# A change to a kernel

A Trainium2 kernel in Tile. Each change is traced through the code before it is run; then its result is given, and at the end why.

## The inputs

From the reference program:

~~~python
D_MODEL = 1024
BATCH = 1
SEQ = 512
DEPTH = 2
GRID_W = 64
CTX_LEN = 256
N_MIXERS = 2
GLA_HEADS = 4
GLA_DK = D_MODEL // 2
GLA_DV = D_MODEL
GLA_DK_HEAD = GLA_DK // GLA_HEADS
GLA_DV_HEAD = GLA_DV // GLA_HEADS
GLA_LOW_RANK = 16
GLA_GATE_NORM = 16.0
GLA_CHUNK = 64
ROPE_BASE = 10000.0
NA_HEADS = 16
NA_HEAD_DIM = D_MODEL // NA_HEADS
NA_KH = 8
NA_KW = 16
D_FF = 2816
CONV_W = 3
EPS = 1e-6
BLOCK = 128
MLA_HEADS = 8
MLA_NOPE = 64
MLA_ROPE = 32
MLA_V = 64
MLA_Q_RANK = 384
MLA_KV_RANK = 256
SB_HEADS = 8
SB_DIM = 64
RET_HEADS = 8
RET_DK = 64
RET_DV = 64
BRANCH_WIDTH = 512
N_BRANCH = 3
D_FF_2 = 4 * D_MODEL
IN_SIZES = (MLA_Q_RANK, MLA_KV_RANK, MLA_ROPE,
            SB_HEADS * SB_DIM, SB_HEADS * SB_DIM, SB_HEADS * SB_DIM,
            RET_HEADS * RET_DK, RET_HEADS * RET_DK, RET_HEADS * RET_DV, RET_HEADS * RET_DV,
            N_BRANCH * D_MODEL)
D_IN = sum(IN_SIZES)
_drawn_inputs = setup_inputs
def setup_inputs(seed=0):
    out = dict(first_inputs(seed))
    for name, value in second_inputs(seed + 1).items():
        if name != "x":
            out[name + "_2"] = value
    return out
def setup_inputs(seed=0):
    import zlib
    import numpy as np
    out = dict(_drawn_inputs(seed))
    spreads = {}
    factors = {'norm1_g': 4.853,
     'norm2_g': 4.669,
     'ffn_conv_b': 7.171,
     'gla_a_b': 4.37,
     'gla_norm_g': 8.0,
     'na_rpb': 8.0,
     'norm_mix_g_2': 2.799,
     'mla_q_norm_g_2': 8.0,
     'mla_kv_norm_g_2': 8.0,
     'ret_norm_g_2': 6.805,
     'final_norm_g_2': 8.12,
     'norm_mlp_g_2': 5.118}
    for name, (base, spread) in spreads.items():
        noise = np.random.default_rng([zlib.crc32(name.encode()), seed]).standard_normal(out[name].shape)
        drawn = base * np.exp(spread * noise) if base else spread * noise
        out[name] = __import__('jax').numpy.asarray(drawn.astype(out[name].dtype))
    for name, factor in factors.items():
        out[name] = (out[name] * factor).astype(out[name].dtype)
    return out
~~~

## The kernel

This version passes the check below. Parts that the changes do not touch are left out, as marked.

~~~python
from contextlib import ExitStack
import numpy as np
import concourse.bass as bass
import concourse.tile as tile
from concourse import mybir
F32 = mybir.dt.float32
F32R = mybir.dt.float32r
U32 = mybir.dt.uint32
I32 = mybir.dt.int32
AF = mybir.ActivationFunctionType
ALU = mybir.AluOpType
AX = mybir.AxisListType
PSUM = bass.MemoryType.PSUM
P = 128
NL = 512
NC = 256
NT = NL + NC
KD = 8
EPS = 1e-6
NEG = -1.0e30
VEC = {}
CON = {}
def _vec_layout():
    off = 0
    for name, n in (
        ("norm1_g", 16), ("norm2_g", 16), ("final_g", 8),
        ("conv_w", 2 * 3 * 22), ("conv_b", 2 * 22), ("gla_norm_g", 2),
        ("norm_mix_g", 16), ("mla_q_norm_g", 6), ("mla_kv_norm_g", 4),
# ... lines 29 to 34 left out
def _con_layout():
    off = 0
    for name, n in (
        ("ident", P), ("ones", P), ("invr", 1), ("invm", 1), ("sgr", 1), ("sgm", 1), ("pio2", 1),
# ... lines 39 to 42 left out
        off += n
    return off
NCON = _con_layout()
NCON0 = CON["uf"][0]
SEGS = (8, 7, 7)
T2 = 16
LEVELS = (64, 32, 16, 8, 4, 2, 1)
def _constants():
    i = np.arange(P)
    row, col = i[:, None], i[None, :]
    c = np.zeros((P, NCON), np.float32)
    def put(name, a):
        o, n = CON[name]
        c[:, o:o + n] = a
    put("ident", np.eye(P))
# ... lines 58 to 80 left out
    pos = np.where((i < 64)[:, None], (t // 64)[None, :], (t % 64)[None, :]).astype(np.float32)
# ... lines 82 to 84 left out
    r, cq = i // 16, i % 16
# ... lines 86 to 115 left out
def _lay_out(inp):
# ... lines 117 to 150 left out
    a2 = np.zeros((64, 512), np.float32)
# ... lines 152 to 156 left out
    for l in range(2):
        out[f"ffn_in{l}"] = _wt(g["ffn_w_in"][l], 8, P)
        wo = g["ffn_w_out"][l]
        c0 = 0
# ... lines 161 to 170 left out
    for l in range(2):
        w = g["w_in_2"][l]
        pe = w[:, 640:672]
        sw = np.concatenate([pe[:, 16:], pe[:, :16]], 1)
# ... lines 175 to 188 left out
class Net:
    def __init__(self, tc, io):
        self.tc, self.nc, self.io = tc, tc.nc, io
        self.tap = lambda name, ap: None
    def sb(self, pool, shape, tag, bufs=1, dt=F32):
        return pool.tile(list(shape), dt, tag=tag, bufs=bufs, name=tag)
    def s2(self):
        return self.ps.tile([P, 1024], F32, tag="s2", bufs=2, name="s2")
    def mm(self):
        return self.ps.tile([P, 512], F32, tag="mm", bufs=self.nmm, name="mm")
    def con(self, name):
        o, n = CON[name]
        if o >= NCON0:
            b, t = self.cst2
            return t[:, o - b:o - b + n]
        return self.cst[:, o:o + n]
# ... lines 205 to 210 left out
        o, _ = VEC[name]
        return self.vecs[:, o + j:o + j + n]
    def weight(self, src, n):
        nc = self.nc
        st = self.W.tile([P, 1024], F32, tag="wst", bufs=2, name="wst")
        nc.sync.dma_start(out=st[:, :n], in_=src)
        hi = self.W.tile([P, 1024], F32R, tag="whi", bufs=3, name="whi")
        lo = self.W.tile([P, 1024], F32R, tag="wlo", bufs=3, name="wlo")
        nc.scalar.activation(out=hi[:, :n], in_=st[:, :n], func=AF.Copy)
        nc.vector.tensor_tensor(out=lo[:, :n], in0=st[:, :n], in1=hi[:, :n].bitcast(F32), op=ALU.subtract)
        return hi, lo
    def split(self, hi, lo, src):
        self.nc.scalar.activation(out=hi, in_=src, func=AF.Copy)
        self.nc.vector.tensor_tensor(out=lo, in0=src, in1=hi.bitcast(F32), op=ALU.subtract)
    def mm3(self, outs, whi, wlo, xs, first, last):
        nc = self.nc
        for o, (xh, xl) in zip(outs, xs):
            nc.tensor.matmul(o, whi, xh, start=first, stop=False)
        for o, (xh, xl) in zip(outs, xs):
            nc.tensor.matmul(o, whi, xl, start=False, stop=False)
        for o, (xh, xl) in zip(outs, xs):
            nc.tensor.matmul(o, wlo, xh, start=False, stop=last)
    def setup(self, ctx):
        tc, nc, io = self.tc, self.nc, self.io
        ent = ctx.enter_context
        self.C = ent(tc.tile_pool(name="const", bufs=1))
        self.W = ent(tc.tile_pool(name="wts", bufs=1))
# ... lines 238 to 241 left out
    def rstd(self, out, acc, n, feats):
        nc = self.nc
        ps = self.mm() if n <= 512 else self.s2()
        for o in range(0, n, 512):
            e = min(n, o + 512)
            nc.tensor.matmul(ps[:, o:e], self.con("ones"), acc[:, o:e], start=True, stop=True)
        nc.scalar.activation(out=out[:, :n], in_=ps[:, :n], func=AF.Ln, scale=1.0 / feats, bias=self.eps)
        nc.scalar.activation(out=out[:, :n], in_=out[:, :n], func=AF.Exp, scale=-0.5)
    def ada(self, sg):
        nc, io = self.nc, self.io
        ps = self.mm()
        for kc in range(KD):
            for half in range(2):
                st = self.W.tile([P, 1024], F32, tag="wst", bufs=2, name="wst")
# ... lines 256 to 260 left out
        t = self.W.tile([P, 1024], F32, tag="wst", bufs=2, name="wst")
# ... lines 262 to 275 left out
        acc = self.sb(pool, [P, NT], *tags["acc"])
# ... lines 277 to 280 left out
                sq = self.sb(pool, [P, NT], *tags["sq"])
# ... lines 282 to 284 left out
    def modulate(self, pool, x, gs, sh, shoff, hh, hl, parts, tags, perm=False):
        nc = self.nc
        lo, hi = min(p[0] for p in parts), max(p[1] for p in parts)
        acc = self.sumsq(pool, x, KD, lo, hi, tags)
        rs = self.sb(pool, [P, NT], *tags["rs"])
        self.rstd(rs[:, lo:hi], acc[:, lo:hi], hi - lo, 1024)
        for j in range(KD):
            t = self.sb(pool, [P, NT], *tags["sq"])
# ... lines 293 to 308 left out
        nc, io = self.nc, self.io
# ... lines 310 to 320 left out
    def gla(self, x, hh, hl, y, pool):
        nc, io = self.nc, self.io
# ... lines 323 to 327 left out
        a2 = pool.tile([64, 512], F32, name="a2")
# ... lines 329 to 332 left out
        whi, wlo = self.weight(io["gla_a1"][0, 0], 512)
# ... lines 334 to 341 left out
        def proj(piece):
            whi, wlo = self.weight(io["gla_qkr"][piece, 0], 1024)
            pl, pc = self.mm(), self.mm()
            for k in range(KD):
                self.mm3([pl, pc[:, :NC]], whi[:, P * k:P * k + P], wlo[:, P * k:P * k + P], xs[k], k == 0, k == KD - 1)
            return pl, pc
        def chunks(t):
            return t.rearrange("p (n c) -> p n c", c=P)
        for h in range(4):
            qk = self.sb(pool, [P, 2, NT], "qk", 2)
# ... lines 352 to 390 left out
            for ln, hw in enumerate(LEVELS):
                nb = NT // (2 * hw)
                E = self.sb(pool, [P, 2, NT], "E", 3)
# ... lines 394 to 433 left out
            F = []
# ... lines 435 to 449 left out
                    nc.tensor.transpose(tp[:, n * P:n * P + P], f[:, 1, n * P:n * P + P], self.con("ident"))
# ... lines 451 to 496 left out
        nc, io = self.nc, self.io
        gate = self.mod[sg]
# ... lines 499 to 515 left out
    def ffn(self, l, x, hh, hl, sg, pool, parts):
        nc, io = self.nc, self.io
        lo, hi = min(p[0] for p in parts), max(p[1] for p in parts)
        mod = self.mod[sg]
        def proj(piece):
            outs = [self.mm() for _ in parts]
            whi, wlo = self.weight(io[f"ffn_in{l}"][piece, 0], 1024)
            for k in range(KD):
                self.mm3([o[:, :b - a] for o, (a, b, r) in zip(outs, parts)], whi[:, P * k:P * k + P],
                         wlo[:, P * k:P * k + P], [(hh[:, k, a:b], hl[:, k, a:b]) for a, b, r in parts],
                         k == 0, k == KD - 1)
            return outs
        c0 = 0
        for s, cnt in enumerate(SEGS):
            hid = []
            for n in range(c0, c0 + cnt):
                cv = self.sb(pool, [P, NT], "cv", 2)
                w0, w1, w2 = (self.vec("conv_w", 66 * l + 22 * i + n) for i in range(3))
                for o, (a, b, r) in zip(proj(n), parts):
                    nc.scalar.activation(out=cv[:, a:b], in_=o[:, :b - a], func=AF.Identity, scale=w1,
                                         bias=self.vec("conv_b", 22 * l + n))
# ... lines 537 to 549 left out
    def na(self, x, hh, hl, yh, yl, pool):
        nc, io = self.nc, self.io
# ... lines 552 to 557 left out
        for p in range(8):
# ... lines 559 to 573 left out
            if p % 2 == 0:
                v = self.sb(pool, [P, 6, 256], "v", 2)
                w2 = [self.weight(io["na_v"][p // 2, i], 1024) for i in range(2)]
                for n2 in range(3):
                    pv = self.mm()
                    for m in range(2):
                        n = 2 * n2 + m
                        for j in range(KD):
# ... lines 582 to 584 left out
                            xh, xl = hh[:, j, n * P:n * P + P], hl[:, j, n * P:n * P + P]
# ... lines 586 to 591 left out
            for e in range(2):
                h = 2 * p + e
                raw = self.sb(pool, [P, 8, 48], "rpb", 2)
                src = io["na_rpb"]
# ... lines 596 to 605 left out
                R = slice(64 * e, 64 * e + 64)
                for b in range(4):
# ... lines 608 to 613 left out
                    S = self.sb(pool, [P, 384], "S", 2)
                    m = self.sb(pool, [P, 4], "m", 4)
                    nc.vector.tensor_tensor_reduce(out=S[:, :w], in0=s[:, :w],
                                                   in1=bm[:, BO[b]:BO[b] + cnt].rearrange("p d i j -> p (d i j)"),
                                                   op0=ALU.add, op1=ALU.max, scale=1.0, scalar=-3.0e38,
                                                   accum_out=m[:, 0:1])
# ... lines 620 to 622 left out
                    pt = self.sb(pool, [P, 640], "P", 2)
                    nc.scalar.activation(out=pt[:, :w], in_=S[:, :w], func=AF.Exp, bias=m[:, 0:1], accum_out=m[:, 2:3])
                    nc.scalar.activation(out=pt[:, w:w + NC], in_=s[:, 512:768], func=AF.Exp, bias=m[:, 0:1],
                                         accum_out=m[:, 3:4])
                    nc.vector.tensor_tensor(out=m[:, 2:3], in0=m[:, 2:3], in1=m[:, 3:4], op=ALU.add)
                    nc.vector.reciprocal(out=m[:, 2:3], in_=m[:, 2:3])
                    nc.vector.tensor_scalar(out=pt[:, :w + NC], in0=pt[:, :w + NC], scalar1=m[:, 2:3], scalar2=None,
                                            op0=ALU.mult)
                    tp = self.s2()
                    for c in range(cnt + 2):
                        nc.tensor.transpose(tp[:, c * P:c * P + P], pt[:, c * P:c * P + P], self.con("ident"))
                    T = self.sb(pool, [P, 640], "T", 2)
                    if b % 2:
                        nc.scalar.activation(out=T[:, :w + NC], in_=tp[:, :w + NC], func=AF.Copy)
                    else:
                        nc.vector.tensor_copy(T[:, :w + NC], tp[:, :w + NC])
                    toks = [2 + c for c in range(k0, k1)] + [0, 1]
                    for i, n in enumerate(toks):
                        nc.tensor.matmul(po[R, b * P:b * P + P], v[:, n, P * (p % 2) + 64 * e:P * (p % 2) + 64 * e + 64],
                                         T[:, i * P:i * P + P], start=(i == 0), stop=(i == len(toks) - 1))
# ... lines 643 to 651 stand in the diff
        c2 = float(np.float32(round((2 * np.pi - c1) * 2 ** 19) / 2 ** 19))
# ... lines 653 to 660 stand in the diff
            nc.vector.tensor_scalar(out=n, in0=n, scalar1=magic, scalar2=None, op0=ALU.subtract)
            for c in (c1, c2, c3):
                nc.vector.scalar_tensor_tensor(out=a, in0=n, scalar=-c, in1=a, op0=ALU.mult, op1=ALU.add)
# ... lines 664 to 667 left out
            nc.scalar.activation(out=cs, in_=n, func=AF.Sin, scale=-1.0, bias=self.con("pio2"))
            nc.scalar.activation(out=sn, in_=a, func=AF.Sin)
            nc.vector.tensor_scalar(out=sn, in0=sn, scalar1=self.con("sg" + name), scalar2=None, op0=ALU.mult)
# ... lines 671 to 673 left out
        self.qt = keep.tile([P, NL], F32, name="qt")
        nc.vector.memset(self.qt[0:64], 1.0)
        nc.vector.tensor_copy(self.qt[64:96], cm[64:96])
        nc.vector.tensor_copy(self.qt[96:128], sm[96:128])
        self.kt = cm
# ... lines 679 to 685 stand in the diff
        nc.vector.tensor_copy(self.rc[:, 4, :], self.con("ident"))
        self.tri_sb_r, self.neg_sb_r, self.neg_mla_r, self.nones_r, self.ident_r = (self.rc[:, i, :] for i in range(5))
    def norm2(self, pool, x, gname, l, xh, xl):
        nc = self.nc
        acc = self.sb(pool, [P, NL], "acc", 1)
        for j in range(KD):
            g = self.vec(gname, 8 * l + j)
            nc.scalar.activation(out=xh[:, j, :], in_=x[:, j, :], func=AF.Copy, scale=g)
            nc.vector.scalar_tensor_tensor(out=xl[:, j, :], in0=x[:, j, :], scalar=g, in1=xh[:, j, :].bitcast(F32),
                                           op0=ALU.mult, op1=ALU.subtract)
# ... lines 696 to 702 stand in the diff
    def rstd_tok(self, out, acc, feats):
        nc = self.nc
        ps = self.mm()
        for n in range(4):
            nc.tensor.matmul(ps[:, n:n + 1], acc[:, n * P:n * P + P], self.con("ones")[:, 0:1], start=True, stop=True)
        nc.scalar.activation(out=out, in_=ps[:, 0:4], func=AF.Ln, scale=1.0 / feats, bias=self.eps)
        nc.scalar.activation(out=out, in_=out, func=AF.Exp, scale=-0.5)
    def fproj(self, src, xs, kc, col0=0, stride=P, m=P, w=None):
        nc = self.nc
        whi, wlo = w or self.weight(src, kc * stride)
        o = self.mm()
        for k in range(kc):
# ... lines 715 to 736 stand in the diff
                    pv = self.mm()
                    for m in range(2):
                        n = 2 * n2 + m
                        o = pv[:, 256 * m:256 * m + 256]
                        for k in range(KD):
                            wh, wl = w2[k // 4]
                            ws = slice(256 * (k % 4), 256 * (k % 4) + 256)
                            a, b = xh[:, k, n * P:n * P + P], xl[:, k, n * P:n * P + P]
                            nc.tensor.matmul(o, a, wh[:, ws], start=(k == 0), stop=False)
                            nc.tensor.matmul(o, a, wl[:, ws], start=False, stop=False)
# ... lines 747 to 797 stand in the diff
            for k in range(2):
                a, b = ckv[k][0][:, n * P:n * P + P], ckv[k][1][:, n * P:n * P + P]
                nc.tensor.matmul(o, a, wv[0][:, k * 512:k * 512 + 512], start=(k == 0), stop=False)
                nc.tensor.matmul(o, a, wv[1][:, k * 512:k * 512 + 512], start=False, stop=False)
                nc.tensor.matmul(o, b, wv[0][:, k * 512:k * 512 + 512], start=False, stop=(k == 1))
# ... lines 803 to 939 stand in the diff
                vh = rv[half][:, n, :].rearrange("p (h e) -> p h e", e=64)
                mu = self.sb(pool, [P, 4, 1], "mu", 2)
# ... lines 942 to 1007 stand in the diff
        rsb = self.sb(pool, [P, NL], "rsb", 1)
        self.rstd(rsb, acc, NL, 1024)
        xs = [(xh[:, k, :], xl[:, k, :]) for k in range(KD)]
        for s in range(4):
            hid = []
            for n in range(8):
                o = self.fproj(io[f"w_up{l}"][8 * s + n, 0], xs, KD)
                t = self.sb(pool, [P, NL], "t2", T2)
                nc.vector.scalar_tensor_tensor(out=t, in0=o, scalar=0.0, in1=rsb, op0=ALU.max, op1=ALU.mult)
                yh = self.sb(pool, [P, NL], "y", self.ny, F32R)
                yl = self.sb(pool, [P, NL], "y", self.ny, F32R)
                nc.gpsimd.tensor_tensor(out=t, in0=t, in1=t, op=ALU.mult)
                self.split(yh, yl, t)
                hid.append((yh, yl))
            for n in range(KD):
                o = self.fproj(io[f"w_dn{l}"][n, s], hid, KD)
                nc.vector.tensor_tensor(out=x[:, n, :], in0=x[:, n, :], in1=o, op=ALU.add)
class _Shift:
    def __init__(self, ap, off):
        self.ap, self.off = ap, off
    def __getitem__(self, key):
        return self.ap[key[0], slice(key[1].start - self.off, key[1].stop - self.off)]
def emit(tc, io):
    nc = tc.nc
    net = Net(tc, io)
    with ExitStack() as top:
        net.setup(top)
        LATP, CTXP = (NC, NT, 0), (0, NC, 1)
        with ExitStack() as b1:
            pool = lambda n: tc.tile_pool(name=n, bufs=1)
            net.nmm = 4
            net.ps = b1.enter_context(tc.tile_pool(name="psum1", bufs=1, space=PSUM))
            H = b1.enter_context(pool("H"))
            hh = H.tile([P, KD, NT], F32R, name="hh")
            hl = H.tile([P, KD, NT], F32R, name="hl")
            with ExitStack() as g:
                XY = g.enter_context(pool("XY"))
                with ExitStack() as gg:
                    G = gg.enter_context(tc.tile_pool(name="G", bufs=1))
# ... lines 1047 to 1058 left out
            with ExitStack() as f:
# ... lines 1060 to 1065 left out
                with pool("F0") as F:
                    gs = net.gains(2, 0, "norm2_g", 0)
                    net.modulate(F, x, gs, net.mod[1], 8, hh, hl, [CTXP, LATP],
                                 dict(acc=("acc", 1), rs=("rs", 1), sq=("cv", 2), hu=("hu", 2)))
                    net.ffn(0, x, hh, hl, 2, F, [LATP, CTXP])
                with pool("N") as N:
# ... lines 1072 to 1074 left out
                    net.modulate(N, x, gs, net.mod[3], 8, hh, hl, [CTXP, LATP],
                                 dict(acc=("k", 2), rs=("v", 2), sq=("T", 2), hu=("P", 2)), perm=True)
# ... lines 1077 to 1079 left out
                X = top.enter_context(tc.tile_pool(name="x2", bufs=1, side="right"))
                x2 = X.tile([P, KD, NL], F32, name="x2")
                with pool("F1") as F:
                    gs = net.gains(5, 0, "norm2_g", 1)
                    net.modulate(F, x, gs, net.mod[4], 8, hh, hl, [LATP],
                                 dict(acc=("acc", 1), rs=("rs", 1), sq=("cv", 2), hu=("hu", 2)))
                    net.ffn(1, x, hh, hl, 5, F, [LATP])
                    acc = net.sumsq(F, x, KD, NC, NT, dict(acc=("acc", 1), sq=("cv", 2)))
                    rs = net.sb(F, [P, NT], "rs", 1)
                    net.rstd(rs[:, NC:NT], acc[:, NC:NT], NL, 1024)
                    for j in range(KD):
# ... lines 1091 to 1108 stand in the diff
            G = b2.enter_context(tc.tile_pool(name="fin", bufs=1))
            acc = net.sb(G, [P, NL], "acc", 1)
            for j in range(KD):
                if j == 0:
                    nc.scalar.activation(out=acc, in_=x2[:, j, :], func=AF.Square)
                else:
                    sq = net.sb(G, [P, NL], "t2", T2)
                    nc.scalar.activation(out=sq, in_=x2[:, j, :], func=AF.Square)
                    nc.vector.tensor_tensor(out=acc, in0=acc, in1=sq, op=ALU.add)
            rs = net.sb(G, [P, NL], "rsb", 1)
            net.rstd(rs, acc, NL, 1024)
            for j in range(KD):
                o = net.sb(G, [P, NL], "t2", T2)
                nc.vector.scalar_tensor_tensor(out=o, in0=x2[:, j, :], scalar=net.vec("final_norm_g", j), in1=rs,
                                               op0=ALU.mult, op1=ALU.mult)
                nc.sync.dma_start(out=io["out"][:, j, :], in_=o)
def kernel(**inputs):
    import concourse.bacc as bacc
    from concourse.bass_utils import run_bass_kernel_spmd
    nc = bacc.Bacc("TRN2", target_bir_lowering=False, num_devices=1)
    arrays = _lay_out(inputs)
    io = {}
    for name, a in arrays.items():
        io[name] = nc.dram_tensor(name, a.shape, mybir.dt.from_np(a.dtype), kind="ExternalInput").ap()
    io["out"] = nc.dram_tensor("out", (P, KD, NL), F32, kind="ExternalOutput").ap()
# ... lines 1134 to 1138 left out
~~~

## The check

Each version is built for the chip and then run in the instruction-level simulator with its race detector on. The run must end, and the outputs must be finite and agree with the reference within bounds. A version can fail by a data race, a semaphore race, a deadlock, NaN or inf, wrong values, a read of memory that it has not written, or a refusal by the build. The simulator fills memory that was never written with NaN and refuses most reads of bytes that still belong to an earlier tile. Tile gives a tile its slot at its first write; tiles of one tag take their slots in the order in which the code first writes them, while other ready work may be reordered; a deadlock over slots is found when the kernel is built.

## Change 1, to the kernel above

~~~diff
--- before.py
+++ after.py
@@ -643,9 +643,9 @@
             self.split(yh[:, p, :], yl[:, p, :], po)
     def tables(self, keep, pool):
         nc, io = self.nc, self.io
-        pos = self.sb(pool, [P, NL], "t2", T2, I32)
+        pos = self.sb(pool, [P, NL], "ta", 8, I32)
         nc.scalar.dma_start(out=pos, in_=io["pos"].to_broadcast([P, NL]))
-        pf = self.sb(pool, [P, NL], "t2", T2)
+        pf = self.sb(pool, [P, NL], "ta", 8)
         nc.vector.tensor_copy(pf, pos)
         magic = 12582912.0
         c1 = 6.28125
@@ -653,8 +653,8 @@
         c3 = float(np.float32(2 * np.pi - c1 - c2))
         out = []
         for name in ("r", "m"):
-            a = self.sb(pool, [P, NL], "t2", T2)
-            n = self.sb(pool, [P, NL], "t2", T2)
+            a = self.sb(pool, [P, NL], "ta", 8)
+            n = self.sb(pool, [P, NL], "ta", 8)
             nc.vector.tensor_scalar(out=a, in0=pf, scalar1=self.con("inv" + name), scalar2=None, op0=ALU.mult)
             nc.vector.tensor_scalar(out=n, in0=a, scalar1=float(np.float32(1 / (2 * np.pi))), scalar2=magic,
                                     op0=ALU.mult, op1=ALU.add)
@@ -679,7 +679,7 @@
         nc.vector.tensor_copy(self.kt[0:64], sm[0:64])
         self.load_con(keep, "mask_sb", "blk64")
         o = CON["tri_sb"][0]
-        st = self.sb(pool, [P, NL], "t2", T2)
+        st = self.sb(pool, [P, NL], "ta", 8)
         nc.scalar.dma_start(out=st, in_=io["con"][:, o:o + 4 * P])
         self.rc = keep.tile([P, 5, P], F32R, name="rc")
         nc.vector.tensor_copy(self.rc[:, 0:4, :], st.rearrange("p (n q) -> p n q", q=P))
@@ -696,7 +696,7 @@
             if j == 0:
                 nc.scalar.activation(out=acc, in_=x[:, j, :], func=AF.Square)
             else:
-                sq = self.sb(pool, [P, NL], "t2", T2)
+                sq = self.sb(pool, [P, NL], "sq", 2)
                 nc.scalar.activation(out=sq, in_=x[:, j, :], func=AF.Square)
                 nc.gpsimd.tensor_tensor(out=acc, in0=acc, in1=sq, op=ALU.add)
         return acc
@@ -715,22 +715,29 @@
             c = slice(k * stride + col0, k * stride + col0 + m)
             self.mm3([o[:m]], whi[:, c], wlo[:, c], [xs[k]], k == 0, k == kc - 1)
         return o
-    def mix(self, l, x, xh, xl, pool):
+    def mix(self, l, x, xd, xh, xl, pool):
         nc, io = self.nc, self.io
-        def t2(dt=F32):
-            return self.sb(pool, [P, NL], "t2", T2, dt)
         acc = self.norm2(pool, x, "norm_mix_g", l, xh, xl)
         rsb = self.sb(pool, [P, NL], "rsb", 1)
         self.rstd(rsb, acc, NL, 1024)
         rst = self.sb(pool, [P, 4], "rst", 1)
         self.rstd_tok(rst, acc, 1024)
+        for j in range(KD):
+            nc.gpsimd.dma_start(out=xd[:, j, :], in_=x[:, j, :])
+        tag = lambda name, n, dt=F32: self.sb(pool, [P, NL], name, n, dt)
+        tf = lambda dt=F32: tag("tf", 4, dt)
+        ta = lambda dt=F32: tag("ta", 8, dt)
+        th = lambda: tag("th", 8, F32R)
+        ty = lambda: tag("ty", 10, F32R)
+        ma = lambda: self.ps.tile([P, NL], F32, tag="ma", bufs=4, name="ma")
+        yps = lambda: self.ps.tile([P, NL], F32, tag="yp", bufs=1, name="yp")
         xs = [(xh[:, k, :], xl[:, k, :]) for k in range(KD)]
         def proj(piece):
             return self.fproj(io[f"w_in{l}"][piece, 0], xs, KD)
         def vproj(i):
             vs = []
             for half in range(2):
-                v = self.sb(pool, [P, 4, 256], "v", 3)
+                v = self.sb(pool, [P, 4, 256], "v", 4)
                 vs.append(v)
                 w2 = [self.weight(io[f"w_v{l}"][2 * i + half, j], 1024) for j in range(2)]
                 for n2 in range(2):
@@ -747,51 +754,60 @@
                             nc.tensor.matmul(o, b, wh[:, ws], start=False, stop=(k == KD - 1))
                         nc.scalar.activation(out=v[:, n, :], in_=o, func=AF.Copy, scale=rst[:, n:n + 1])
             return vs
-        cqh, cql = [], []
-        stats = []
-        for lo, hi, gname, feats in ((0, 3, "mla_q_norm_g", 384), (3, 5, "mla_kv_norm_g", 256)):
-            a2 = self.sb(pool, [P, NL], "t2", T2)
+        def scaled(out, ps, sc=None):
+            if sc is None:
+                nc.vector.tensor_tensor(out=out, in0=ps, in1=rsb, op=ALU.mult)
+            else:
+                nc.vector.scalar_tensor_tensor(out=out, in0=ps, scalar=sc, in1=rsb, op0=ALU.mult, op1=ALU.mult)
+            return out
+        def sbqk(p):
+            return [scaled(tag("s8", 8), proj(piece), sc) for piece, sc in ((6 + p, 0.125), (10 + p, None))]
+        cq, stats = [], []
+        for lo, hi, gname in ((0, 3, "mla_q_norm_g"), (3, 5, "mla_kv_norm_g")):
+            a2 = ta()
             for j in range(lo, hi):
-                c = t2()
-                nc.vector.tensor_tensor(out=c, in0=proj(j), in1=rsb, op=ALU.mult)
+                c = scaled(ta(), proj(j))
                 g = self.vec(gname, (hi - lo) * l + j - lo)
-                h1 = self.sb(pool, [P, NL], "g2", 16, F32R)
-                l1 = self.sb(pool, [P, NL], "g2", 16, F32R)
+                h1, l1 = ty(), ty()
                 nc.scalar.activation(out=h1, in_=c, func=AF.Copy, scale=g)
                 nc.vector.scalar_tensor_tensor(out=l1, in0=c, scalar=g, in1=h1.bitcast(F32), op0=ALU.mult,
                                                op1=ALU.subtract)
-                cqh.append(h1)
-                cql.append(l1)
+                cq.append((h1, l1))
                 if j == lo:
                     nc.scalar.activation(out=a2, in_=c, func=AF.Square)
                 else:
-                    s = t2()
+                    s = ta()
                     nc.scalar.activation(out=s, in_=c, func=AF.Square)
                     nc.gpsimd.tensor_tensor(out=a2, in0=a2, in1=s, op=ALU.add)
             stats.append(a2)
-        rq = self.sb(pool, [P, NL], "rr", 2)
-        self.rstd(rq, stats[0], NL, 384)
-        nc.vector.scalar_tensor_tensor(out=rq, in0=self.qt, scalar=96.0 ** -0.5, in1=rq, op0=ALU.mult, op1=ALU.mult)
-        rkv = self.sb(pool, [P, NL], "rr", 2)
-        self.rstd(rkv, stats[1], NL, 256)
-        rkt = self.sb(pool, [P, 4], "rkt", 1)
-        self.rstd_tok(rkt, stats[1], 256)
-        cq = list(zip(cqh[:3], cql[:3]))
-        ckv = list(zip(cqh[3:], cql[3:]))
+        cq, ckv = cq[:3], cq[3:]
         pk = proj(5)
-        tk = t2()
+        tk = tf()
         nc.vector.tensor_tensor(out=tk, in0=self.kt, in1=rsb, op=ALU.mult)
-        t1 = t2()
+        t1 = tf()
         nc.vector.tensor_tensor(out=t1[64:128], in0=pk[0:64], in1=tk[0:64], op=ALU.mult)
         nc.vector.tensor_tensor(out=tk[64:128], in0=pk[64:128], in1=tk[64:128], op=ALU.mult)
         nc.vector.tensor_tensor(out=t1[64:128], in0=t1[64:128], in1=tk[64:128], op=ALU.add)
         kk = []
         for i in range(2):
-            kh = self.sb(pool, [P, NL], "g2", 16, F32R)
-            kl = self.sb(pool, [P, NL], "g2", 16, F32R)
+            kh, kl = th(), th()
             self.split(kh[64:128], kl[64:128], t1[64:128])
             kk.append((kh, kl))
-        vm = [self.sb(pool, [P, 4, 256], "v", 3) for _ in range(2)]
+        rkv = ta()
+        self.rstd(rkv, stats[1], NL, 256)
+        rkt = self.sb(pool, [P, 4], "rkt", 1)
+        self.rstd_tok(rkt, stats[1], 256)
+        rq = ta()
+        self.rstd(rq, stats[0], NL, 384)
+        nc.vector.scalar_tensor_tensor(out=rq, in0=self.qt, scalar=96.0 ** -0.5, in1=rq, op0=ALU.mult, op1=ALU.mult)
+        sb = [sbqk(0)]
+        wk = self.weight(io[f"w_uk{l}"][0, 0], 1024)
+        kraw = []
+        for p in range(4):
+            t = tag("k4", 4)
+            nc.vector.tensor_tensor(out=t, in0=self.fproj(None, ckv, 2, P * p, 512, P, wk), in1=rkv, op=ALU.mult)
+            kraw.append(t)
+        vm = [self.sb(pool, [P, 4, 256], "v", 4) for _ in range(2)]
         wv = self.weight(io[f"w_uv{l}"][0, 0], 1024)
         for n in range(4):
             o = self.mm()
@@ -803,137 +819,141 @@
             for half in range(2):
                 nc.scalar.activation(out=vm[half][:, n, :], in_=o[:, 256 * half:256 * half + 256], func=AF.Copy,
                                      scale=rkt[:, n:n + 1])
-        def ytiles():
-            return (self.sb(pool, [P, NL], "y", self.ny, F32R), self.sb(pool, [P, NL], "y", self.ny, F32R))
+        qraw = []
+        for p in range(4):
+            wq = self.weight(io[f"w_uq{l}"][p, 0], 768)
+            for e in range(2):
+                q = x[:, 2 * p + e, :]
+                nc.vector.tensor_tensor(out=q, in0=self.fproj(None, cq, 3, P * e, 256, P, wq), in1=rq, op=ALU.mult)
+                qraw.append(q)
         def av(yp, e, v, h, a, sb):
             c = 64 * (h % 4)
             nc.tensor.matmul(yp[64 * e:64 * e + 64, sb * P:], v[h // 4][:, sb, c:c + 64], a, start=(sb == 0),
                              stop=True, skip_group_check=True)
-        merged = []
-        def branch(n, c, ys, wb):
-            g = t2()
-            nc.vector.tensor_tensor(out=g, in0=proj(26 + 8 * n + c), in1=rsb, op=ALU.mult)
-            nc.scalar.activation(out=g, in_=g, func=AF.Tanh, scale=0.5)
-            u = self.fproj(None, ys, 4, P * (c % 2), 256, P, wb)
-            if n == 0:
-                merged.append(self.sb(pool, [P, NL], "g2", 16))
-                nc.vector.scalar_tensor_tensor(out=merged[c], in0=g, scalar=1.0, in1=u, op0=ALU.add, op1=ALU.mult)
-            else:
-                nc.vector.scalar_tensor_tensor(out=g, in0=g, scalar=1.0, in1=u, op0=ALU.add, op1=ALU.mult)
-                nc.gpsimd.tensor_tensor(out=merged[c], in0=merged[c], in1=g, op=ALU.add)
-        def branches(n, ys):
+        def gate(piece, t):
+            scaled(t, proj(piece))
+            nc.scalar.activation(out=t, in_=t, func=AF.Tanh, scale=0.5)
+            return t
+        def up(n, ys):
             for c in range(KD):
                 if c % 2 == 0:
                     wb = self.weight(io[f"w_br{l}"][4 * n + c // 2, 0], 1024)
-                branch(n, c, ys, wb)
-        ya, yb, yc = [], [], []
-        wk = self.weight(io[f"w_uk{l}"][0, 0], 1024)
-        for p in range(4):
-            wq = self.weight(io[f"w_uq{l}"][p, 0], 768)
-            yp = self.mm()
-            for e in range(2):
-                h = 2 * p + e
-                q = t2()
-                nc.vector.tensor_tensor(out=q, in0=self.fproj(None, cq, 3, P * e, 256, P, wq), in1=rq, op=ALU.mult)
-                qh, ql = t2(F32R), t2(F32R)
-                self.split(qh, ql, q)
+                yield c, self.fproj(None, ys, 4, P * (c % 2), 256, P, wb)
+        def pairs(mk):
+            return [(lambda a, b: (self.split(a, b, t), (a, b))[1])(th(), th()) for t in mk]
+        def out_pair(src):
+            y = (ty(), ty())
+            self.split(y[0], y[1], src)
+            return y
+        ya = []
+        blocks = [(h, b) for h in range(8) for b in range(4)]
+        live = {}
+        def mla_scores(h, b):
+            e = h % 2
+            if b == 0:
+                qh, ql = th(), th()
+                nc.scalar.activation(out=qh, in_=qraw[h], func=AF.Copy)
+                nc.gpsimd.tensor_tensor(out=ql, in0=qraw[h], in1=qh.bitcast(F32), op=ALU.subtract)
                 kh, kl = kk[e]
-                kn = t2()
-                nc.vector.tensor_tensor(out=kn[:64], in0=self.fproj(None, ckv, 2, 64 * h, 512, 64, wk)[:64],
-                                        in1=rkv[:64], op=ALU.mult)
-                self.split(kh[:64], kl[:64], kn[:64])
-                pT = [t2() for _ in range(4)]
-                for b in range(4):
-                    w = (b + 1) * P
-                    s = self.mm()
-                    B = slice(b * P, b * P + P)
-                    nc.tensor.matmul(s[:, :w], qh[:, B], kh[:, :w], start=True, stop=False)
-                    nc.tensor.matmul(s[:, :w], qh[:, B], kl[:, :w], start=False, stop=False)
-                    nc.tensor.matmul(s[:, :w], ql[:, B], kh[:, :w], start=False, stop=True)
-                    nc.tensor.matmul(s[:, B], self.ident_r, self.neg_mla_r, start=False, stop=True, skip_group_check=True)
-                    m = self.sb(pool, [P, 2], "m", 4)
-                    nc.vector.tensor_reduce(out=m[:, 0:1], in_=s[:, :w], op=ALU.max, axis=AX.X)
-                    nc.vector.tensor_scalar(out=m[:, 0:1], in0=m[:, 0:1], scalar1=-1.0, scalar2=None, op0=ALU.mult)
-                    pt = t2()
-                    nc.scalar.activation(out=pt[:, :w], in_=s[:, :w], func=AF.Exp, bias=m[:, 0:1], accum_out=m[:, 1:2])
-                    nc.vector.reciprocal(out=m[:, 1:2], in_=m[:, 1:2])
-                    nc.vector.tensor_scalar(out=pt[:, :w], in0=pt[:, :w], scalar1=m[:, 1:2], scalar2=None, op0=ALU.mult)
-                    tp = self.mm()
-                    for c in range(b + 1):
-                        nc.tensor.transpose(tp[:, c * P:c * P + P], pt[:, c * P:c * P + P], self.con("ident"))
-                    for c in range(b + 1):
-                        nc.scalar.activation(out=pT[c][:, B], in_=tp[:, c * P:c * P + P], func=AF.Copy)
-                for b in range(4):
-                    av(yp, e, vm, h, pT[b][:, b * P:], b)
-            y = ytiles()
-            self.split(y[0], y[1], yp)
-            ya.append(y)
+                self.split(kh[:64], kl[:64], kraw[h // 2][64 * e:64 * e + 64])
+                live["q"] = (qh, ql)
+            (qh, ql), (kh, kl) = live["q"], kk[e]
+            w = (b + 1) * P
+            s = ma()
+            B = slice(b * P, b * P + P)
+            nc.tensor.matmul(s[:, :w], qh[:, B], kh[:, :w], start=True, stop=False)
+            nc.tensor.matmul(s[:, :w], qh[:, B], kl[:, :w], start=False, stop=False)
+            nc.tensor.matmul(s[:, :w], ql[:, B], kh[:, :w], start=False, stop=True)
+            nc.tensor.matmul(s[:, B], self.ident_r, self.neg_mla_r, start=False, stop=True, skip_group_check=True)
+            m = self.sb(pool, [P, 2], "m", 6)
+            nc.vector.tensor_reduce(out=m[:, 0:1], in_=s[:, :w], op=ALU.max, axis=AX.X)
+            nc.vector.tensor_scalar(out=m[:, 0:1], in0=m[:, 0:1], scalar1=-1.0, scalar2=None, op0=ALU.mult)
+            pt = ta()
+            nc.scalar.activation(out=pt[:, :w], in_=s[:, :w], func=AF.Exp, bias=m[:, 0:1], accum_out=m[:, 1:2])
+            nc.vector.reciprocal(out=m[:, 1:2], in_=m[:, 1:2])
+            nc.vector.tensor_scalar(out=pt[:, :w], in0=pt[:, :w], scalar1=m[:, 1:2], scalar2=None, op0=ALU.mult)
+            live[h, b] = pt
+        def mla_av(h, b):
+            e = h % 2
+            if e == 0 and b == 0:
+                live["yp"] = yps()
+            yp, pt = live["yp"], live.pop((h, b))
+            w = (b + 1) * P
+            tp = ma()
+            for c in range(b + 1):
+                nc.tensor.transpose(tp[:, c * P:c * P + P], pt[:, c * P:c * P + P], self.con("ident"))
+            T = ta()
+            nc.scalar.activation(out=T[:, :w], in_=tp[:, :w], func=AF.Copy)
+            c0 = 64 * (h % 4)
+            for c in range(b + 1):
+                nc.tensor.matmul(yp[64 * e:64 * e + 64, b * P:b * P + P], vm[h // 4][:, c, c0:c0 + 64],
+                                 T[:, c * P:c * P + P], start=(c == 0), stop=(c == b), skip_group_check=True)
+            if e == 1 and b == 3:
+                ya.append(out_pair(yp))
+        LAG = 2
+        for i in range(len(blocks) + LAG):
+            if i < len(blocks):
+                mla_scores(*blocks[i])
+            if i >= LAG:
+                mla_av(*blocks[i - LAG])
         for i in range(4):
             self.tap(f"ya{i}", ya[i][0].bitcast(F32))
-        branches(0, ya)
+        sb += [sbqk(p) for p in (1, 2, 3)]
         sv = vproj(0)
-        rq8 = self.sb(pool, [P, NL], "rr", 2)
-        nc.vector.tensor_scalar(out=rq8, in0=rsb, scalar1=0.125, scalar2=None, op0=ALU.mult)
+        merged = [gate(26 + c, x[:, c, :]) for c in range(KD)]
+        yb = []
         for p in range(4):
-            qk = []
-            for piece, sc in ((6 + p, rq8), (10 + p, rsb)):
-                t = t2()
-                nc.vector.tensor_tensor(out=t, in0=proj(piece), in1=sc, op=ALU.mult)
-                a, b = self.sb(pool, [P, NL], "g2", 16, F32R), self.sb(pool, [P, NL], "g2", 16, F32R)
-                self.split(a, b, t)
-                qk.append((a, b))
-            (qh, ql), (kh, kl) = qk
-            yp = self.mm()
+            (qh, ql), (kh, kl) = pairs(sb[p])
+            yp = yps()
             for e in range(2):
                 h = 2 * p + e
                 R = slice(64 * e, 64 * e + 64)
                 zs, sps = {}, {}
-                for blocks in ((2, 3), (1,), (0,)):
-                    zt = self.mm()
+                for blk in ((2, 3), (1,), (0,)):
+                    zt = ma()
                     pos = 0
-                    for sb in blocks:
-                        w = NL - sb * P
+                    for s in blk:
+                        w = NL - s * P
                         z = zt[:, pos:pos + w]
-                        S = slice(sb * P, sb * P + P)
-                        nc.tensor.matmul(z, kh[R, S], qh[R, sb * P:], start=(pos == 0), stop=False, skip_group_check=True)
-                        nc.tensor.matmul(z, kh[R, S], ql[R, sb * P:], start=False, stop=False, skip_group_check=True)
-                        nc.tensor.matmul(z, kl[R, S], qh[R, sb * P:], start=False, stop=True, skip_group_check=True)
-                        zs[sb] = (z, pos)
+                        S = slice(s * P, s * P + P)
+                        nc.tensor.matmul(z, kh[R, S], qh[R, s * P:], start=(pos == 0), stop=False, skip_group_check=True)
+                        nc.tensor.matmul(z, kh[R, S], ql[R, s * P:], start=False, stop=False, skip_group_check=True)
+                        nc.tensor.matmul(z, kl[R, S], qh[R, s * P:], start=False, stop=True, skip_group_check=True)
+                        zs[s] = (z, pos)
                         pos += w
-                    l1 = t2()
+                    l1 = ta()
                     nc.scalar.activation(out=l1[:, :pos], in_=zt[:, :pos], func=AF.Abs)
                     nc.scalar.activation(out=l1[:, :pos], in_=l1[:, :pos], func=AF.Exp, scale=-1.0)
                     nc.scalar.activation(out=l1[:, :pos], in_=l1[:, :pos], func=AF.Ln, bias=1.0)
                     nc.vector.scalar_tensor_tensor(out=l1[:, :pos], in0=zt[:, :pos], scalar=0.0, in1=l1[:, :pos],
                                                    op0=ALU.max, op1=ALU.add)
-                    sh, sl = t2(F32R), t2(F32R)
-                    for sb in blocks:
-                        o = zs[sb][1]
+                    sh, sl = ta(F32R), ta(F32R)
+                    for s in blk:
+                        o = zs[s][1]
                         nc.gpsimd.tensor_tensor(out=l1[:, o:o + P], in0=l1[:, o:o + P], in1=self.con("mask_sb"),
                                                 op=ALU.mult)
-                        sps[sb] = (sh[:, o:o + NL - sb * P], sl[:, o:o + NL - sb * P])
+                        sps[s] = (sh[:, o:o + NL - s * P], sl[:, o:o + NL - s * P])
                     self.split(sh[:, :pos], sl[:, :pos], l1[:, :pos])
-                    for sb in reversed(blocks):
-                        z = zs[sb][0]
-                        for s2 in range(sb, 4):
-                            wt = self.tri_sb_r if s2 == sb else self.nones_r
+                    for s in reversed(blk):
+                        z = zs[s][0]
+                        for s2 in range(s, 4):
+                            wt = self.tri_sb_r if s2 == s else self.nones_r
                             for part in sps[s2]:
-                                nc.tensor.matmul(z[:, (s2 - sb) * P:], wt, part, start=False, stop=True,
+                                nc.tensor.matmul(z[:, (s2 - s) * P:], wt, part, start=False, stop=True,
                                                  skip_group_check=True)
                         nc.tensor.matmul(z[:, :P], self.ident_r, self.neg_sb_r, start=False, stop=True,
                                          skip_group_check=True)
                     nc.scalar.activation(out=l1[:, :pos], in_=zt[:, :pos], func=AF.Exp)
-                    for sb in blocks:
-                        o = zs[sb][1]
-                        zs[sb] = (l1[:, o:o + NL - sb * P],)
-                for sb in range(4):
-                    av(yp, e, sv, h, zs[sb][0], sb)
-            y = ytiles()
-            self.split(y[0], y[1], yp)
-            yb.append(y)
+                    for s in blk:
+                        o = zs[s][1]
+                        zs[s] = (l1[:, o:o + NL - s * P],)
+                for s in range(4):
+                    av(yp, e, sv, h, zs[s][0], s)
+            yb.append(out_pair(yp))
         for i in range(4):
             self.tap(f"yb{i}", yb[i][0].bitcast(F32))
-        branches(1, yb)
+        for c, u in up(0, ya):
+            nc.vector.scalar_tensor_tensor(out=merged[c], in0=merged[c], scalar=1.0, in1=u, op0=ALU.add, op1=ALU.mult)
         rv = vproj(1)
         for n in range(4):
             for half in range(2):
@@ -942,66 +962,75 @@
                 nc.vector.tensor_reduce(out=mu[:, :, 0], in_=vh, op=ALU.add, axis=AX.X)
                 nc.vector.tensor_scalar(out=mu, in0=mu, scalar1=1.0 / 64, scalar2=None, op0=ALU.mult)
                 nc.vector.tensor_tensor(out=vh, in0=vh, in1=mu.to_broadcast([P, 4, 64]), op=ALU.subtract)
+        rt, rg = [], []
         for p in range(4):
             qk = []
             for i in range(2):
-                raw, sw = t2(), t2()
-                nc.vector.tensor_tensor(out=raw, in0=proj(14 + 4 * i + p), in1=rsb, op=ALU.mult)
+                raw, sw = tag("s8", 8), tf()
+                scaled(raw, proj(14 + 4 * i + p))
                 for b in range(4):
                     nc.scalar.dma_start(out=sw[32 * b:32 * b + 32], in_=raw[32 * (b ^ 1):32 * (b ^ 1) + 32])
                 nc.gpsimd.tensor_tensor(out=sw, in0=sw, in1=self.sinr, op=ALU.mult)
                 nc.vector.tensor_tensor(out=raw, in0=raw, in1=self.cosr, op=ALU.mult)
                 nc.vector.tensor_tensor(out=raw, in0=raw, in1=sw, op=ALU.add)
-                a, b = self.sb(pool, [P, NL], "g2", 16, F32R), self.sb(pool, [P, NL], "g2", 16, F32R)
-                self.split(a, b, raw)
-                qk.append((a, b))
-            (qh, ql), (kh, kl) = qk
-            yp = self.mm()
+                qk.append(raw)
+            rt.append(qk)
+            rg.append(scaled(tag("k4", 4), proj(22 + p)))
+        yc = []
+        for p in range(4):
+            (qh, ql), (kh, kl) = pairs(rt[p])
+            yp = yps()
             for e in range(2):
                 h = 2 * p + e
                 R = slice(64 * e, 64 * e + 64)
-                D = t2()
+                D = ta()
                 nc.scalar.dma_start(out=D, in_=io["decay"][:, h * NL:h * NL + NL])
-                for sb in range(4):
-                    w = NL - sb * P
-                    S = slice(sb * P, sb * P + P)
-                    z = self.mm()[:, :w]
-                    nc.tensor.matmul(z, kh[R, S], qh[R, sb * P:], start=True, stop=False)
-                    nc.tensor.matmul(z, kh[R, S], ql[R, sb * P:], start=False, stop=False)
-                    nc.tensor.matmul(z, kl[R, S], qh[R, sb * P:], start=False, stop=True)
-                    a = t2()
+                for s in range(4):
+                    w = NL - s * P
+                    S = slice(s * P, s * P + P)
+                    z = ma()[:, :w]
+                    nc.tensor.matmul(z, kh[R, S], qh[R, s * P:], start=True, stop=False)
+                    nc.tensor.matmul(z, kh[R, S], ql[R, s * P:], start=False, stop=False)
+                    nc.tensor.matmul(z, kl[R, S], qh[R, s * P:], start=False, stop=True)
+                    a = ta()
                     nc.vector.tensor_tensor(out=a[:, :w], in0=z, in1=D[:, :w], op=ALU.mult)
-                    av(yp, e, rv, h, a[:, :w], sb)
-            sq = t2()
+                    av(yp, e, rv, h, a[:, :w], s)
+            sq = ta()
             nc.scalar.activation(out=sq, in_=yp, func=AF.Square)
-            vp = self.mm()
+            vp = ma()
             nc.tensor.matmul(vp, self.con("blk64"), sq, start=True, stop=True)
-            rs = t2()
+            rs = ta()
             nc.scalar.activation(out=rs, in_=vp, func=AF.Ln, bias=self.eps)
             nc.scalar.activation(out=rs, in_=rs, func=AF.Exp, scale=-0.5)
             nc.vector.tensor_tensor(out=rs, in0=yp, in1=rs, op=ALU.mult)
-            g = t2()
-            nc.vector.tensor_tensor(out=g, in0=proj(22 + p), in1=rsb, op=ALU.mult)
+            g = rg[p]
             nc.scalar.activation(out=g, in_=g, func=AF.Silu)
             nc.vector.scalar_tensor_tensor(out=rs, in0=rs, scalar=self.vec("ret_norm_g", 4 * l + p), in1=g, op0=ALU.mult,
                                            op1=ALU.mult)
-            y = ytiles()
-            self.split(y[0], y[1], rs)
-            yc.append(y)
+            yc.append(out_pair(rs))
         for i in range(4):
             self.tap(f"yc{i}", yc[i][0].bitcast(F32))
-        branches(2, yc)
+        def merge(c, g, u):
+            nc.vector.scalar_tensor_tensor(out=g, in0=g, scalar=1.0, in1=u, op0=ALU.add, op1=ALU.mult)
+            nc.gpsimd.tensor_tensor(out=merged[c], in0=merged[c], in1=g, op=ALU.add)
+        for n, ys in ((1, yb), (2, yc)):
+            us = up(n, ys)
+            for c in range(KD):
+                g = gate(26 + 8 * n + c, tf())
+                merge(c, g, next(us)[1])
+        ms = []
         for c in range(KD):
             self.tap(f"merged{c}", merged[c])
-        mh, ml = xh, xl
-        for c in range(KD):
-            nc.scalar.activation(out=mh[:, c, :], in_=merged[c], func=AF.Copy, scale=0.5)
-            nc.vector.scalar_tensor_tensor(out=ml[:, c, :], in0=merged[c], scalar=0.5, in1=mh[:, c, :].bitcast(F32),
-                                           op0=ALU.mult, op1=ALU.subtract)
-        ms = [(mh[:, k, :], ml[:, k, :]) for k in range(KD)]
+            mh, ml = tag("s8", 8, F32R), th()
+            nc.scalar.activation(out=mh, in_=merged[c], func=AF.Copy, scale=0.5)
+            nc.vector.scalar_tensor_tensor(out=ml, in0=merged[c], scalar=0.5, in1=mh.bitcast(F32), op0=ALU.mult,
+                                           op1=ALU.subtract)
+            ms.append((mh, ml))
         for n in range(KD):
+            r = ta()
+            nc.scalar.dma_start(out=r, in_=xd[:, n, :])
             o = self.fproj(io[f"w_out{l}"][n, 0], ms, KD)
-            nc.vector.tensor_tensor(out=x[:, n, :], in0=x[:, n, :], in1=o, op=ALU.add)
+            nc.vector.tensor_tensor(out=x[:, n, :], in0=r, in1=o, op=ALU.add)
     def mlp(self, l, x, xh, xl, pool):
         nc, io = self.nc, self.io
         acc = self.norm2(pool, x, "norm_mlp_g", l, xh, xl)
@@ -1091,18 +1120,19 @@
                         nc.vector.scalar_tensor_tensor(out=x2[:, j, :], in0=x[:, j, NC:NT], scalar=net.vec("final_g", j),
                                                        in1=rs[:, NC:NT], op0=ALU.mult, op1=ALU.mult)
         with ExitStack() as b2:
-            net.nmm = 8
+            net.nmm = 3
             net.ps = b2.enter_context(tc.tile_pool(name="psum2", bufs=1, space=PSUM))
             H = b2.enter_context(tc.tile_pool(name="H2", bufs=1))
             xh = H.tile([P, KD, NL], F32R, name="xh")
             xl = H.tile([P, KD, NL], F32R, name="xl")
             TB = b2.enter_context(tc.tile_pool(name="TB", bufs=1))
+            DR = b2.enter_context(tc.tile_pool(name="spill", bufs=1, space=bass.MemoryType.DRAM))
+            xd = DR.tile([P, KD, NL], F32, name="xd")
             for l in range(2):
                 with tc.tile_pool(name=f"mix{l}", bufs=1) as G:
                     if l == 0:
                         net.tables(TB, G)
-                    net.ny = 12
-                    net.mix(l, x2, xh, xl, G)
+                    net.mix(l, x2, xd, xh, xl, G)
                 with tc.tile_pool(name=f"mlp{l}", bufs=1) as G:
                     net.ny = 20
                     net.mlp(l, x2, xh, xl, G)
~~~

### Trace

1. Hunks in order.
 - `tables`: temporaries move from "t2"/16 to "ta"/8.
 - `norm2`: `sq` moves to tag "sq", 2 slots; shared with `mlp`.
 - `mix` head: `x` is spilled to the DRAM tile `xd`. New tags are tf 4, ta 8, th 8, ty 10, s8 8 and k4 4, and v grows from 3 slots to 4. PSUM tags "ma" 4 and "yp" 1 are added.
 - Latents: `cq` pairs move to ty; statistics and rstd tiles move to ta. K is projected in pairs into `kraw`.
 - MLA: `qraw` lives in `x`; scores and AV are staggered by LAG 2.
 - SB branch: operands are projected early into s8, temporaries come from ta, `merged` sits in `x`, and `up(0, ya)` is deferred.
 - Retention: `rt` in s8, `rg` in k4; `ms` in s8 and th; the residual is reloaded from `xd`.
 - Driver: `nmm` 8 becomes 3, and the DRAM pool is added.

2. PSUM. mm 3 + ma 4 + yp 1 = 8 banks of 2 KiB. `rstd` with n=512 takes `self.mm()`, so no "s2" tile is asked for in the printed code of this phase. The banks fit.

3. SBUF for `mix`. Old: t2 32 + g2 32 + y 24 + v 12 + rr 4 + acc 2 + rsb 2 = 108 KiB. New: ta 16 + tf 8 + th 16 + ty 20 + s8 16 + k4 8 + v 16 + acc 2 + sq 4 + rsb 2 = 108 KiB. Only "m" grows, by two tiny slots. In `mlp`, "sq" adds 4 KiB to about 76, still below the mix pool. No space refusal is indicated.

4. `tables` on ta: pos, pf, a, n, a, n, st make seven tiles against eight slots. The printed lines do not overrun, whatever their lifetimes.

5. Spill. `nc.gpsimd.dma_start(out=xd[:, j, :], in_=x[:, j, :])` reads `x` before `qraw` overwrites it; both are Tile tiles, so the write-after-read is tracked. Is x overwritten at the end while `merged` is still needed? `x[:, n, :]` is written after `o`, which reads all of `ms`, and `ms` has by then read all eight `merged[c]`. `xd` is written before the reload `in_=xd[:, n, :]`, tracked too. Layer 1's spill follows layer 0's reloads by the same tracking.

6. th. `kk` holds 4 throughout MLA; each head takes 2, so two heads in flight give 8. Then `pairs` takes 4 at a time. At the end, `ml` takes 8 and `mh` takes 8 of s8, with all earlier users finished. Both counts close exactly.

7. ty 10. Latents use 3·2 + 2·2 = 10 and die before the first `out_pair` in program order. Next `ya` holds 8. `yb` p=0 takes the last 2, and p=1 finds none, while `up(0, ya)` is written after the yb loop. Is that a deadlock? `up(0, ya)` needs weights, mm banks, `merged` gates and ya, none of which comes from yb; the yb loop takes only ma and yp banks. No mm, wst, whi or wlo tile is first written inside that loop, so `up(0, ya)` is ready work that may run ahead and release all eight. The same holds for `yc` against `up(1, yb)`, whose tf tiles follow only the sw tiles. The count overruns on paper, yet a legal order exists.

8. s8 and v. `sb` holds 8; `rt` raws wait for `pairs(sb[p])`, which does not depend on rt. `vm` 2 + `sv` 2 = 4, and `rv` takes vm's slots. k4: kraw 4, then rg 4. None closes a cycle.

9. MLA on ta. stats, c and s stay at four or fewer; rkv and rq die before the scores. With LAG 2, three `pt` plus a `T` or two give five. In `mla_av`, starts repeat on one bank, but each column block's group ends before the next begins and only bits are cleared, so finished columns keep their data. The arithmetic is sound.

10. Operand starts. `self.split(kh[:64], kl[:64], kraw[h // 2][64 * e:64 * e + 64])` for e=1 gives a vector `tensor_tensor` with in0 in SBUF at partition 64 and in1 (`hi.bitcast(F32)`) in SBUF at partition 0. The Trainium skill's VectorE page ("VectorE: DVE Perf Modes") states that the compiler back end refuses a `tensor_tensor` whose SBUF inputs start at different partitions, NCC_IBIR297. The removed code projected each head to `[:64]` and never did this. Tile's ordering avoids the hang, not that refusal. This is a real suspicion for H, at a stage after scheduling.

11. SB branch on ta, one head (p=0, e=0). At (2,3): `l1 = ta()`, then `sh, sl = ta(F32R), ta(F32R)`: 3 tiles. Can they die soon? `sps[2]`, `sps[3]` point into sh and sl, and `for s2 in range(s, 4)` reads them again for s=1 and s=0. l1 becomes `zs[2]`, `zs[3]`, read by `av(yp, e, sv, h, zs[s][0], s)` after the loop. At (1,): three more, 6 live; its sh and sl are needed for s=0, its l1 for av. At (0,): l1 is the seventh, sh (written by the scalar half of split) the eighth, sl the ninth. The tag has 8 slots.

12. Can any of the first eight be released before sl of (0,) is written?
 - l1(2,3) and l1(1): av with s=0 comes first on overlapping yp columns with `start=(sb == 0)`; s=1..3 accumulate behind it. It needs l1(0) after its final Exp, which reads zt after all tri/nones matmuls.
 - sh and sl of (2,3) and (1): the s=0 row begins with s2=0, whose second part is the missing sl; s2=1, 2, 3 accumulate into overlapping columns of z after it.
 - l1(0) is the source of sl, and is read and rewritten later.
 - sh(0) is read by sl's subtraction and by the s2=0 matmul.
 
 Every holder waits on the ninth tile and the ninth waits on a holder. Unlike step 7, no ready work elsewhere touches these tiles. Under "t2" with 16 slots nine fitted.

13. Retention on ta: D, a, sq, rs stay at eight or fewer without being forced. Residual `r` has one live tile per n. Nothing more there.

14. Weighing. The nine-against-eight cycle on "ta" in the first stick-breaking head holds on every schedule and would be found when Tile allots slots. The mixed-partition subtraction of step 10 would be refused only by the later back end, so it ranks second. Forecast: the build stops with a slot deadlock.

Verdict before the run: it deadlocks (chance of passing: 4 in 100).

### Result

The version deadlocked.

~~~text
DeadlockException: Deadlock detected!
Tile ma_16437 (needed by I-16438, InstMatmult from kernel.py::919) is waiting for a slot of tag 'ma' (without tag= or offset=, a tile's tag is its name) of pool 'psum2' (bufs=4); all of that tag's slots are held by ma_16319, ma_16347, ma_16374, ma_16396.
Tile ta_16329 (needed by I-16332, InstTensorTensor from kernel.py::224) is waiting for a slot of tag 'ta' (without tag= or offset=, a tile's tag is its name) of pool 'mix0' (bufs=8); all of that tag's slots are held by ta_16277, ta_16282, ta_16283, ta_16301, ta_16306, ta_16307, ta_16323, ta_16328.
Tile th_16762 (needed by I-16764, InstActivation from kernel.py::223) is waiting for a slot of tag 'th' (without tag= or offset=, a tile's tag is its name) of pool 'mix0' (bufs=8); all of that tag's slots are held by th_16428, th_16429, th_16432, th_16433, th_16595, th_16596, th_16599, th_16600.
Tile s8_17672 (needed by I-17705, InstTensorTensor from kernel.py::759) is waiting for a slot of tag 's8' (without tag= or offset=, a tile's tag is its name) of pool 'mix0' (bufs=8); all of that tag's slots are held by s8_15701, s8_15734, s8_17327, s8_17368, s8_17442, s8_17483, s8_17557, s8_17598.
Tile whi_18259 (needed by I-18261, InstActivation from kernel.py::219) is waiting for a slot of tag 'whi' (without tag= or offset=, a tile's tag is its name) of pool 'wts' (bufs=3); all of that tag's slots are held by whi_18155, whi_18177, whi_18226.
Tile wst_18328 (needed by I-18329, InstDMACopy from kernel.py::216) is waiting for a slot of tag 'wst' (without tag= or offset=, a tile's tag is its name) of pool 'wts' (bufs=2); all of that tag's slots are held by wst_18257, wst_18279.
If the tiles on a line above must be live at the same time, raise bufs= for their tag or give some of them another tag.
  line 1164, in kernel: with tile.TileContext(nc) as tc:
~~~

## Trying a fix

Steps 11 and 12 found it: ta_16329 is the ninth "ta" tile, the `sl` of block (0,), written at line 224, while ta_16277 to ta_16328 hold all 8 slots. One head must keep at most eight there; tag "tf", idle in this branch, can carry each `sh`.

~~~diff
--- before.py
+++ after.py
@@ -928,5 +928,5 @@
                     nc.vector.scalar_tensor_tensor(out=l1[:, :pos], in0=zt[:, :pos], scalar=0.0, in1=l1[:, :pos],
                                                    op0=ALU.max, op1=ALU.add)
-                    sh, sl = ta(F32R), ta(F32R)
+                    sh, sl = tf(F32R), ta(F32R)
                     for s in blk:
                         o = zs[s][1]
~~~

One head now holds six of 8 "ta" slots and three of 4 "tf" slots, with no added SBUF. The later `sw` tiles wait for the last head, which needs nothing from them, so no cycle arises on "tf". The yb loop still relies on `up(0, ya)` running ahead to free "ty". A refusal of the `kraw` split at partition 64, or a fault in left-out lines, remains possible; a pass is still the likelier end. Chance of passing: 77 in 100.

The patched version passed the check.

The pass confirms that six "ta" and three "tf" tiles per head fit; the patched version was not run on a chip. The patch cures the fault and keeps the change. It gives up some freedom: the first `sw` tiles of retention must now follow the last head's `sh` tiles on "tf". The forecast's "wait for the last head" is too broad: that head holds three of 4 slots, so the first `sw` can take the fourth.

## Why change 1 failed

The deciding rule comes from the message: a tile waits while all slots of its tag are held. The code supplies the lifetimes, which no reordering can shorten here, since each holder's last use comes with or after the missing tile's first write. In the kernel before the change the same nine tiles came from "t2" with 16 slots.

On a chip. The build stops while the instructions are being ordered, so no program exists and nothing reaches a chip.

The trace in hindsight. Steps 11 and 12 decided it, and both hold.

Step 7's reading of "ty" is borne out: the patched version keeps ten slots and the deferred `up(0, ya)`, and it passed.

Step 10's suspicion did not show in the check. The patched version keeps the `kraw` split, with in0 at partition 64 against in1 at partition 0 for e=1, and the build did not refuse it. The Trainium skill's page "VectorE: DVE Perf Modes" says that the compiler back end refuses such a `tensor_tensor`; the passing run shows only that this check did not.

Step 4 counted only the printed lines of `tables`, and some of its lines are left out; the patched version leaves that function as change 1 made it and passed.

To carry over. When temporaries move to a smaller tag, count every tile of one head that later rows or a closing `av` loop still read, including the second half of a split, and compare that count with the new number of slots.
